# A change to a kernel

A Trainium2 kernel in Tile. Each change is traced through the code before it is run; then its result is given, and at the end why.

## The inputs

From the reference program:

~~~python
D_MODEL = 1024
BATCH = 1
SEQ = 512
DEPTH = 2
GRID_W = 64
N_MIXERS = 4
GROUP_WIDTH = D_MODEL // N_MIXERS
HEAD_DIM = 64
Q_BLOCK = 128
EPS = 1e-6
NA_HEADS = GROUP_WIDTH // HEAD_DIM
NA_WIN_ROWS = 8
NA_WIN_COLS = 16
DIFF_HEADS = GROUP_WIDTH // HEAD_DIM
DIFF_QK_DIM = HEAD_DIM // 2
DIFF_V_DIM = HEAD_DIM
GQA_HEADS = GROUP_WIDTH // HEAD_DIM
GQA_KV_HEADS = GQA_HEADS // 2
ROPE_THETA = 10000.0
MLA_HEADS = GROUP_WIDTH // HEAD_DIM
MLA_Q_LORA = GROUP_WIDTH
MLA_KV_LORA = GROUP_WIDTH // 2
MLA_NOPE_DIM = HEAD_DIM
MLA_ROPE_DIM = HEAD_DIM // 2
MLA_V_DIM = HEAD_DIM
D_FF = -(-8 * D_MODEL // (3 * 256)) * 256
IN_SIZES = (
    NA_HEADS * HEAD_DIM, NA_HEADS * HEAD_DIM, NA_HEADS * HEAD_DIM,
    DIFF_HEADS * 2 * DIFF_QK_DIM, DIFF_HEADS * 2 * DIFF_QK_DIM, DIFF_HEADS * DIFF_V_DIM,
    GQA_HEADS * HEAD_DIM, GQA_KV_HEADS * HEAD_DIM, GQA_KV_HEADS * HEAD_DIM,
    MLA_Q_LORA, MLA_KV_LORA, MLA_ROPE_DIM,
)
IN_WIDTH = sum(IN_SIZES)
def setup_inputs(seed: int = 0) -> dict:
    key = jax.random.key(seed)
    ks = jax.random.split(key, 21)
    def normal(k, shape, scale):
        return scale * jax.random.normal(k, shape, jnp.float32)
    def gain(k, shape):
        return 1.0 + normal(k, shape, 0.05)
    return {
        "x": normal(ks[0], (BATCH, SEQ, D_MODEL), 1.0),
        "pre_mix_norm": gain(ks[1], (DEPTH, D_MODEL)),
        "w_in": normal(ks[2], (DEPTH, D_MODEL, IN_WIDTH), D_MODEL ** -0.5),
        "na_rel_bias": normal(ks[3], (DEPTH, NA_HEADS, 2 * NA_WIN_ROWS - 1, 2 * NA_WIN_COLS - 1), 0.1),
        "diff_lambda_q1": normal(ks[4], (DEPTH, DIFF_QK_DIM), 0.1),
        "diff_lambda_k1": normal(ks[5], (DEPTH, DIFF_QK_DIM), 0.1),
        "diff_lambda_q2": normal(ks[6], (DEPTH, DIFF_QK_DIM), 0.1),
        "diff_lambda_k2": normal(ks[7], (DEPTH, DIFF_QK_DIM), 0.1),
        "diff_subln": gain(ks[8], (DEPTH, DIFF_V_DIM)),
        "gqa_q_norm": gain(ks[9], (DEPTH, HEAD_DIM)),
        "gqa_k_norm": gain(ks[10], (DEPTH, HEAD_DIM)),
        "mla_q_norm": gain(ks[11], (DEPTH, MLA_Q_LORA)),
        "mla_kv_norm": gain(ks[12], (DEPTH, MLA_KV_LORA)),
        "mla_w_uq": normal(ks[13], (DEPTH, MLA_Q_LORA, MLA_HEADS * (MLA_NOPE_DIM + MLA_ROPE_DIM)), MLA_Q_LORA ** -0.5),
        "mla_w_ukv": normal(ks[14], (DEPTH, MLA_KV_LORA, MLA_HEADS * (MLA_NOPE_DIM + MLA_V_DIM)), MLA_KV_LORA ** -0.5),
        "w_o": normal(ks[15], (DEPTH, MIX_WIDTH, D_MODEL), MIX_WIDTH ** -0.5),
        "post_mix_norm": gain(ks[16], (DEPTH, D_MODEL)),
        "pre_ffn_norm": gain(ks[17], (DEPTH, D_MODEL)),
        "ffn_w_gate_up": normal(ks[18], (DEPTH, D_MODEL, 2 * D_FF), D_MODEL ** -0.5),
        "ffn_w_down": normal(ks[19], (DEPTH, D_FF, D_MODEL), D_FF ** -0.5),
        "post_ffn_norm": gain(ks[20], (DEPTH, D_MODEL)),
    }
def setup_inputs(seed=0):
    import zlib
    import numpy as np
    out = dict(_drawn_inputs(seed))
    spreads = {}
    factors = {'na_rel_bias': 3.024,
     'diff_lambda_q2': 15.057,
     'gqa_q_norm': 8.0,
     'gqa_k_norm': 8.0,
     'mla_q_norm': 7.344,
     'mla_kv_norm': 4.343,
     'diff_lambda_q1': 2.822}
    for name, (base, spread) in spreads.items():
        noise = np.random.default_rng([zlib.crc32(name.encode()), seed]).standard_normal(out[name].shape)
        drawn = base * np.exp(spread * noise) if base else spread * noise
        out[name] = __import__('jax').numpy.asarray(drawn.astype(out[name].dtype))
    for name, factor in factors.items():
        out[name] = (out[name] * factor).astype(out[name].dtype)
    return out
~~~

## The kernel

This version passes the check below.

~~~python
import math
from contextlib import ExitStack
import concourse.bass as bass
import concourse.tile as tile
from concourse import mybir
from concourse.masks import make_identity
from concourse._compat import with_exitstack
F32 = mybir.dt.float32
F32R = mybir.dt.float32r
AF = mybir.ActivationFunctionType
ALU = mybir.AluOpType
AX = mybir.AxisListType
P = 128
S = 512
D = 1024
DEPTH = 2
EPS = 1e-6
NT = S // P
ND = D // P
NF = 2816 // P
CH = 1024
ATTN_SCALE = 64 ** -0.5
DIFF_SCALE = 32 ** -0.5
MLA_SCALE = 96 ** -0.5
@with_exitstack
def encoder_kernel(
    ctx: ExitStack,
    tc: tile.TileContext,
    x, win_f, win_v, win_g, win_m, wuq, wukv, wo, wgu, wdn, nrm, natab, alibi,
    gqw, mlw, subw, lamv, cosg, sing, cosk, sink, cosq, sinq, out,
):
    nc = tc.nc
    V, A, G, PE, SP = nc.vector, nc.scalar, nc.gpsimd, nc.tensor, nc.sync
    const = ctx.enter_context(tc.tile_pool(name="const", bufs=1))
    wp = ctx.enter_context(tc.tile_pool(name="wp", bufs=1))
    gp = ctx.enter_context(tc.tile_pool(name="gp", bufs=1))
    sm = ctx.enter_context(tc.tile_pool(name="sm", bufs=1))
    ps = ctx.enter_context(tc.tile_pool(name="ps", bufs=1, space=bass.MemoryType.PSUM))
    PSB = {"mm": 2, "sc": 3, "tp": 2, "av": 1}
    def bank(tag):
        return ps.tile([P, 512], F32, name=f"ps_{tag}", tag=tag, bufs=PSB[tag])
    def small(n, tag, bufs=8):
        return sm.tile([P, n], F32, name=tag, tag=tag, bufs=bufs)
    ident = const.tile([P, P], F32, name="ident")
    make_identity(nc, ident)
    mhalf = const.tile([P, 8], F32, name="mhalf")
    V.memset(mhalf, -0.5)
    bones = const.tile([P, 2], F32, name="bones")
    V.memset(bones, 0.0)
    V.memset(bones[0:64, 0:1], 1.0)
    V.memset(bones[64:128, 1:2], 1.0)
    cosg_t = const.tile([P, NT, 64], F32, name="cosg_t")
    sing_t = const.tile([P, NT, 64], F32, name="sing_t")
    cosk_t = const.tile([P, NT, 32], F32, name="cosk_t")
    sink_t = const.tile([P, NT, 32], F32, name="sink_t")
    xs = gp.tile([P, NT, D], F32, name="xs")
    for t in range(NT):
        SP.dma_start(xs[:, t, :], x[:, t, :])
    def load_norm(l, j):
        w = gp.tile([P, D], F32, name="nw", tag="nw", bufs=1)
        SP.dma_start(w, nrm[l, j])
        return w
    wcnt = [0]
    def load_w(src, n, lo_eng="v"):
        raw = wp.tile([P, CH], F32, name="raw", tag="raw", bufs=3)
        hi = wp.tile([P, CH], F32R, name="whi", tag="whi", bufs=4)
        lo = wp.tile([P, CH], F32R, name="wlo", tag="wlo", bufs=4)
        SP.dma_start(raw[:, :n], src)
        A.activation(hi[:, :n], raw[:, :n], AF.Copy)
        e = G if lo_eng == "g" else V
        e.tensor_tensor(lo[:, :n], raw[:, :n], hi[:, :n].bitcast(F32), ALU.subtract)
        return hi, lo
    def rstd_from(ss, n, inv):
        r = small(n, "rs")
        V.tensor_scalar(r, ss, inv, EPS, ALU.mult, ALU.add)
        o = small(n, "rstd")
        G.tensor_tensor(o, r, mhalf[:, :n], ALU.pow)
        return o
    def split(dst_hi, dst_lo, src, scale=None):
        if scale is None:
            A.activation(dst_hi, src, AF.Copy)
            V.tensor_tensor(dst_lo, src, dst_hi.bitcast(F32), ALU.subtract)
        else:
            A.activation(dst_hi, src, AF.Copy if isinstance(scale, float) else AF.Identity, scale=scale)
            V.scalar_tensor_tensor(dst_lo, src, scale, dst_hi.bitcast(F32), ALU.mult, ALU.subtract)
    def mm3(o, lh, ll, rh, rl, start, stop):
        PE.matmul(o, lh, rh, start=start, stop=False)
        PE.matmul(o, ll, rh, start=False, stop=False)
        PE.matmul(o, lh, rl, start=False, stop=stop)
    def prenorm_tile(t, w, hT_h, hT_l, wk):
        ss = small(1, "ss")
        junk = wk.tile([P, D], F32, name="junk", tag="junk", bufs=1)
        A.activation(junk, xs[:, t, :], AF.Square, accum_out=ss)
        r = rstd_from(ss, 1, 1.0 / D)
        xn = wk.tile([P, D], F32, name="xn", tag="xn", bufs=1)
        V.scalar_tensor_tensor(xn, xs[:, t, :], r, w, ALU.mult, ALU.mult)
        for g in range(2):
            tp = bank("tp")
            for j in range(4):
                d = 4 * g + j
                PE.transpose(tp[:, j * P:(j + 1) * P], xn[:, d * P:(d + 1) * P], ident)
            tv = tp.rearrange("p (j q) -> p j q", j=4)
            split(hT_h[:, 4 * g:4 * g + 4, t * P:(t + 1) * P],
                  hT_l[:, 4 * g:4 * g + 4, t * P:(t + 1) * P], tv)
    def postnorm_tile(t, halves, w, tmp):
        ss = small(2, "ss2")
        for h in range(2):
            junk = tmp()
            A.activation(junk, halves[h], AF.Square, accum_out=ss[:, h:h + 1])
        st = small(1, "sst")
        V.tensor_tensor(st, ss[:, 0:1], ss[:, 1:2], ALU.add)
        r = rstd_from(st, 1, 1.0 / D)
        for h in range(2):
            sl = slice(h * 512, (h + 1) * 512)
            u = tmp()
            V.scalar_tensor_tensor(u, halves[h], r, w[:, sl], ALU.mult, ALU.mult)
            V.tensor_tensor(xs[:, t, sl], xs[:, t, sl], u, ALU.add)
    def new_hT():
        h = gp.tile([P, ND, S], F32R, name="hT_h", tag="hT_h")
        lo = gp.tile([P, ND, S], F32R, name="hT_l", tag="hT_l")
        return h, lo
    SP.dma_start(cosg_t, cosg)
    SP.dma_start(sing_t, sing)
    SP.dma_start(cosk_t, cosk)
    SP.dma_start(sink_t, sink)
    def mixers(l, hT_h, hT_l, ap):
        done = set()
        def stk():
            return ap.tile([P, S], F32R, name="stk", tag="stk", bufs=14)
        def tmp():
            return ap.tile([P, S], F32, name="tmp", tag="tmp", bufs=2)
        def new_mix():
            return ap.tile([P, S], F32, name="mix", tag="mix", bufs=ND)
        def new_p():
            return ap.tile([P, S], F32, name="p", tag="p", bufs=8)
        def new_v():
            return ap.tile([P, NT, P], F32R, name="v", tag="v", bufs=8)
        def new_tab():
            return ap.tile([P, CH], F32, name="tab", tag="tab", bufs=2)
        def proj_feat(src):
            hi, lo = load_w(src, 1024, "g")
            o = bank("mm")
            for d in range(ND):
                sl = slice(d * P, (d + 1) * P)
                mm3(o, hi[:, sl], lo[:, sl], hT_h[:, d, :], hT_l[:, d, :], d == 0, d == ND - 1)
                if d % 2 == 1:
                    yield 1.3
            return o
        def load_tok(src, n):
            return [load_w(src[c], 2 * n, "g") for c in range(4)]
        def proj_tok(ws, n, t):
            o = bank("mm")
            for d in range(ND):
                hi, lo = ws[d // 2]
                sl = slice((d % 2) * n, (d % 2) * n + n)
                tt = slice(t * P, (t + 1) * P)
                mm3(o[:, :n], hT_h[:, d, tt], hT_l[:, d, tt], hi[:, sl], lo[:, sl], d == 0, d == ND - 1)
                if d % 2 == 1:
                    yield 1.3
            return o
        def hl(src, scale=None):
            h, lo = stk(), stk()
            split(h, lo, src, scale)
            return h, lo
        def cp(dst, src):
            SP.dma_start(dst.bitcast(F32), src.bitcast(F32))
        def put_v(tiles, t, src):
            for j, vt in enumerate(tiles):
                s_ = src[:, j * 64:(j + 1) * 64]
                A.activation(vt[:, t, 0:64], s_, AF.Copy)
                V.tensor_tensor(vt[:, t, 64:128], s_, vt[:, t, 0:64].bitcast(F32), ALU.subtract)
        def pair_q(o, scale):
            h, lo = hl(o, scale)
            qa, qb = stk(), stk()
            cp(qa[0:64, :], h[0:64, :])
            cp(qa[64:128, :], lo[0:64, :])
            cp(qb[0:64, :], h[64:128, :])
            cp(qb[64:128, :], lo[64:128, :])
            return qa, qb
        def pair_k(o):
            h, lo = hl(o)
            res = []
            for b in range(2):
                kh, kl = stk(), stk()
                for c in range(2):
                    cp(kh[c * 64:c * 64 + 64, :], h[b * 64:b * 64 + 64, :])
                    cp(kl[c * 64:c * 64 + 64, :], lo[b * 64:b * 64 + 64, :])
                res.append((kh, kl))
            return res
        lambda_init = 0.8 - 0.6 * math.exp(-0.3 * l)
        lv = tmp()
        SP.dma_start(lv[:, 0:P], lamv[l])
        lm = small(64, "lm", 1)
        V.tensor_tensor(lm[:, 0:32], lv[:, 0:32], lv[:, 32:64], ALU.mult)
        V.tensor_tensor(lm[:, 32:64], lv[:, 64:96], lv[:, 96:128], ALU.mult)
        ls = small(2, "ls", 1)
        V.tensor_reduce(ls, lm.rearrange("p (a b) -> p a b", a=2), AX.X, ALU.add)
        le = small(2, "le", 1)
        A.activation(le, ls, AF.Exp)
        nlam = small(1, "nlam", 1)
        V.tensor_tensor(nlam, le[:, 1:2], le[:, 0:1], ALU.subtract)
        V.tensor_scalar(nlam, nlam, -lambda_init, None, ALU.add)
        sw = small(1, "sw", 1)
        SP.dma_start(sw, subw[l])
        V.tensor_scalar(sw, sw, 1.0 - lambda_init, None, ALU.mult)
        gw = ap.tile([P, P], F32, name="gw", tag="gw", bufs=1)
        SP.dma_start(gw, gqw[l])
        mw = small(3, "mw", 1)
        SP.dma_start(mw, mlw[l])
        vts = [None] * ND * 2
        Q = {}
        K = {}
        def proj_stream():
            def diff_stacks(pr):
                o = yield from proj_feat(win_f[l, 2 * pr])
                h, lo = hl(o, DIFF_SCALE)
                qs = []
                for j in range(4):
                    q = stk()
                    for c, s_ in enumerate((h, h, lo, lo)):
                        cp(q[32 * c:32 * c + 32, :], s_[32 * j:32 * j + 32, :])
                    qs.append(q)
                o = yield from proj_feat(win_f[l, 2 * pr + 1])
                h, lo = hl(o)
                ks = []
                for j in range(4):
                    k = stk()
                    for c, s_ in enumerate((h, lo, h, lo)):
                        cp(k[32 * c:32 * c + 32, :], s_[32 * j:32 * j + 32, :])
                    ks.append(k)
                for hh in range(2):
                    Q["df", 2 * pr + hh] = qs[2 * hh:2 * hh + 2]
                    K["df", 2 * pr + hh] = ks[2 * hh:2 * hh + 2]
                done.add(f"df{pr}")
            yield from diff_stacks(0)
            ws = load_tok(win_v[l], 512)
            for j in range(8):
                vts[j] = new_v()
            for t in range(NT):
                o = yield from proj_tok(ws, 512, t)
                put_v(vts[0:8], t, o)
            done.add("v")
            yield from diff_stacks(1)
            for pr in range(2):
                o = yield from proj_feat(win_f[l, 4 + 2 * pr])
                qs = pair_q(o, ATTN_SCALE)
                o = yield from proj_feat(win_f[l, 5 + 2 * pr])
                ks = pair_k(o)
                for hh in range(2):
                    Q["na", 2 * pr + hh] = qs[hh]
                    K["na", 2 * pr + hh] = ks[hh]
                done.add(f"na{pr}")
            ws = load_tok(win_m[l], 416)
            kr = tmp().rearrange("p (t c) -> p t c", t=NT)
            G.memset(kr[:, :, 0:64], 0.0)
            cn = [new_mix().rearrange("p (t c) -> p t c", t=NT) for _ in range(3)]
            for t in range(NT):
                o = yield from proj_tok(ws, 416, t)
                jk = tmp()
                ss = small(2, "mss")
                A.activation(jk[:, 0:256], o[:, 0:256], AF.Square, accum_out=ss[:, 0:1])
                A.activation(jk[:, 256:384], o[:, 256:384], AF.Square, accum_out=ss[:, 1:2])
                V.tensor_scalar(ss[:, 0:1], ss[:, 0:1], 0.5, None, ALU.mult)
                r = rstd_from(ss, 2, 1.0 / 128)
                for j in range(3):
                    V.tensor_scalar(cn[j][:, t, :], o[:, j * P:(j + 1) * P], r[:, j // 2:j // 2 + 1], None, ALU.mult)
                ks_ = small(32, "kst", 2)
                V.tensor_tensor(kr[:, t, 64:96], o[:, 384:416], cosk_t[:, t, :], ALU.mult)
                V.tensor_tensor(ks_[:, 0:16], o[:, 400:416], sink_t[:, t, 0:16], ALU.mult)
                V.tensor_tensor(ks_[:, 16:32], o[:, 384:400], sink_t[:, t, 16:32], ALU.mult)
                V.tensor_tensor(kr[:, t, 64:96], kr[:, t, 64:96], ks_, ALU.add)
            cT = []
            for j in range(3):
                tp = bank("tp")
                for t in range(NT):
                    PE.transpose(tp[:, t * P:(t + 1) * P], cn[j][:, t, :], ident)
                h, lo = stk(), stk()
                split(h, lo, tp, mw[:, j:j + 1])
                cT.append((h, lo))
                yield 0.5
            tp = bank("tp")
            for t in range(NT):
                PE.transpose(tp[0:96, t * P:(t + 1) * P], kr[:, t, 0:96], ident)
            krs = stk()
            split(krs[64:96, :], krs[96:128, :], tp[64:96, :])
            uh, ul = load_w(wuq[l], 1024, "g")
            kh_, kl_ = load_w(wukv[l], 512, "g")
            yield 0.5
            def proj_q(m):
                o = bank("mm")
                for j in range(2):
                    sl = slice((j * 4 + m) * P, (j * 4 + m + 1) * P)
                    mm3(o, uh[:, sl], ul[:, sl], cT[j][0], cT[j][1], j == 0, j == 1)
                return o
            co, si = new_mix(), new_mix()
            SP.dma_start(co, cosq)
            SP.dma_start(si, sinq)
            o1 = proj_q(2)
            o2 = proj_q(3)
            V.scalar_tensor_tensor(co, o1, MLA_SCALE, co, ALU.mult, ALU.mult)
            V.scalar_tensor_tensor(si, o2, MLA_SCALE, si, ALU.mult, ALU.mult)
            V.tensor_tensor(co, co, si, ALU.add)
            yield 2.6
            qr = hl(co)
            for j in range(4):
                vts[12 + j] = new_v()
            for t in range(NT):
                o = bank("mm")
                tt = slice(t * P, (t + 1) * P)
                mm3(o[:, :256], cT[2][0][:, tt], cT[2][1][:, tt], kh_[:, 256:512], kl_[:, 256:512], True, True)
                put_v(vts[12:16], t, o)
                yield 0.35
            for pr in range(2):
                qn = hl(proj_q(pr), MLA_SCALE)
                o = bank("mm")
                sl = slice(pr * P, (pr + 1) * P)
                mm3(o, kh_[:, sl], kl_[:, sl], cT[2][0], cT[2][1], True, True)
                kn = hl(o)
                for hh in range(2):
                    b = slice(64 * hh, 64 * hh + 64)
                    b2 = slice(64 * pr + 32 * hh, 64 * pr + 32 * hh + 32)
                    s4 = [stk() for _ in range(4)]
                    for i in range(2):
                        cp(s4[i][0:64, :], qn[i][b, :])
                        cp(s4[i][64:96, :], qr[i][b2, :])
                        cp(s4[2 + i][0:64, :], kn[i][b, :])
                        cp(s4[2 + i][64:96, :], krs[64 + 32 * i:96 + 32 * i, :])
                    Q["ml", 2 * pr + hh] = s4[0:2]
                    K["ml", 2 * pr + hh] = s4[2:4]
                done.add(f"ml{pr}")
                yield 2.0
            ws = load_tok(win_g[l], 512)
            for j in range(2):
                vts[8 + j] = new_v()
            qk = [new_mix().rearrange("p (t c) -> p t c", t=NT) for _ in range(3)]
            for t in range(NT):
                o = yield from proj_tok(ws, 512, t)
                jk = tmp()
                A.activation(jk[:, 0:384], o[:, 0:384], AF.Square)
                ss = small(6, "gss")
                V.tensor_reduce(ss, jk[:, 0:384].rearrange("p (a b) -> p a b", a=6), AX.X, ALU.add)
                r = rstd_from(ss, 6, 1.0 / 64)
                nf = tmp()[:, 0:384]
                n = nf.rearrange("p (a b) -> p a b", a=6)
                V.tensor_tensor(n, o[:, 0:384].rearrange("p (a b) -> p a b", a=6),
                                r.rearrange("p (a b) -> p a b", b=1).broadcast_to([P, 6, 64]), ALU.mult)
                put_v(vts[8:10], t, o[:, 384:512])
                for a, b, c in ((0, 4, 0), (4, 6, 64)):
                    wb = gw[:, c:c + 64].rearrange("p (a b) -> p a b", a=1).broadcast_to([P, b - a, 64])
                    G.tensor_tensor(n[:, a:b, :], n[:, a:b, :], wb, ALU.mult)
                for j in range(3):
                    cb = cosg_t[:, t, :].rearrange("p (a b) -> p a b", a=1).broadcast_to([P, 2, 64])
                    G.tensor_tensor(qk[j][:, t, :].rearrange("p (a b) -> p a b", a=2), n[:, 2 * j:2 * j + 2, :], cb, ALU.mult)
                rt = tmp()[:, 0:384].rearrange("p (a b) -> p a b", a=6)
                for a in range(2):
                    for b in range(2):
                        d0 = a * 32 + b * 16
                        s0 = a * 32 + (1 - b) * 16
                        sb_ = sing_t[:, t, d0:d0 + 16].rearrange("p (a b) -> p a b", a=1).broadcast_to([P, 6, 16])
                        V.tensor_tensor(rt[:, :, d0:d0 + 16], n[:, :, s0:s0 + 16], sb_, ALU.mult)
                for j in range(3):
                    dst = qk[j][:, t, :].rearrange("p (a b) -> p a b", a=2)
                    V.tensor_tensor(dst, dst, rt[:, 2 * j:2 * j + 2, :], ALU.add)
            def tposed(j):
                tp = bank("tp")
                for t in range(NT):
                    PE.transpose(tp[:, t * P:(t + 1) * P], qk[j][:, t, :], ident)
                return tp
            ks = pair_k(tposed(2))
            yield 0.5
            for pr in range(2):
                qs = pair_q(tposed(pr), ATTN_SCALE)
                for hh in range(2):
                    Q["gq", 2 * pr + hh] = qs[hh]
                    K["gq", 2 * pr + hh] = ks[pr]
                done.add(f"gq{pr}")
                yield 0.5
        stream = proj_stream()
        def pump(us):
            while us > 0:
                try:
                    us -= next(stream)
                except StopIteration:
                    return
        def need(key):
            while key not in done:
                next(stream)
        def softmax_raw(o, bias, dst):
            if bias is None:
                nm = small(1, "nm")
                V.tensor_reduce(nm, o, AX.X, ALU.max, negate=True)
                src = o
            else:
                src = ap.tile([P, S], F32, name="s", tag="s", bufs=2)
                mx = small(1, "mx")
                V.tensor_tensor_reduce(src, o, bias, 1.0, -3.0e38, ALU.add, ALU.max, accum_out=mx)
                nm = small(1, "nm")
                V.tensor_scalar(nm, mx, -1.0, None, ALU.mult)
            den = small(1, "den")
            A.activation(dst, src, AF.Exp, bias=nm, accum_out=den)
            r = small(1, "rden")
            V.reciprocal(r, den)
            return r
        def soft_step(hd, qt):
            kind, i = hd["key"]
            q, k = Q[hd["key"]], K[hd["key"]]
            tt = slice(qt * P, (qt + 1) * P)
            p1 = new_p()
            hd["p"].append(p1)
            if kind == "df":
                p2 = ap.tile([P, S], F32, name="p2", tag="p2", bufs=1)
                rs = []
                for s_, p in ((0, p1), (1, p2)):
                    o = bank("sc")
                    PE.matmul(o, q[s_][:, tt], k[s_], start=True, stop=True)
                    rs.append(softmax_raw(o, hd["tab"][:, 384 - P * qt:896 - P * qt], p))
                lr = small(1, "lr")
                V.tensor_tensor(lr, rs[1], nlam, ALU.mult)
                G.tensor_scalar(p2, p2, lr, 1.0, ALU.mult, ALU.mult)
                V.scalar_tensor_tensor(p1, p1, rs[0], p2, ALU.mult, ALU.add)
                return
            o = bank("sc")
            b = None
            if kind == "ml":
                mm3(o, q[0][0:96, tt], q[1][0:96, tt], k[0][0:96, :], k[1][0:96, :], True, True)
            else:
                PE.matmul(o, q[:, tt], k[0], start=True, stop=False)
                PE.matmul(o, q[:, tt], k[1], start=False, stop=True)
                if kind == "na":
                    b = hd["tab"][:, (7 - 2 * qt) * 64:(7 - 2 * qt) * 64 + S]
            r = softmax_raw(o, b, p1)
            G.tensor_scalar(p1, p1, r, 1.0, ALU.mult, ALU.mult)
        def tp_step(hd, kt):
            tp = bank("tp")
            for qt in range(NT):
                PE.transpose(tp[:, qt * P:(qt + 1) * P], hd["p"][qt][:, kt * P:(kt + 1) * P], ident)
            ph = ap.tile([P, S], F32R, name="pTh", tag="pTh", bufs=2)
            pl = ap.tile([P, S], F32R, name="pTl", tag="pTl", bufs=2)
            split(ph, pl, tp)
            hd["pT"].append((ph, pl))
        def av_step(hd, kt):
            if kt == 0:
                hd["av"] = bank("av")
            ph, pl = hd["pT"][kt]
            PE.matmul(hd["av"], hd["v"][:, kt, :], ph, start=(kt == 0), stop=False)
            PE.matmul(hd["av"], hd["v"][:, kt, :], pl, start=False, stop=(kt == NT - 1))
        def fin_step(hd):
            up = ap.tile([64, S], F32, name="avu", tag="avu", bufs=1)
            A.activation(up, hd["av"][64:128, :], AF.Copy)
            hf = hd["half"] * 64
            V.tensor_tensor(mix[hd["e"]][hf:hf + 64, :], hd["av"][0:64, :], up, ALU.add)
            if hd["key"][0] == "df" and hd["half"] == 1:
                subln(mix[hd["e"]])
        def subln(m):
            sq = tmp()
            A.activation(sq, m, AF.Square)
            o = bank("tp")
            for qt in range(NT):
                PE.matmul(o[:, 2 * qt:2 * qt + 2], sq[:, qt * P:(qt + 1) * P], bones, start=True, stop=True)
            r = rstd_from(o[:, 0:8], 8, 1.0 / 64)
            rv = tmp()
            V.tensor_copy(rv.rearrange("p (a d) -> p a d", a=8),
                          r.rearrange("p (a b) -> p a b", b=1).broadcast_to([P, 8, 64]))
            o2 = bank("tp")
            for qt in range(NT):
                PE.transpose(o2[:, qt * P:(qt + 1) * P], rv[:, qt * P:(qt + 1) * P], ident)
            V.scalar_tensor_tensor(m, m, sw, o2, ALU.mult, ALU.mult)
        heads = []
        for kind, e0, v0, rate in (("df", 2, 4, 2.0), ("na", 0, 0, 1.6), ("ml", 6, 12, 1.3), ("gq", 4, 8, 0)):
            for i in range(4):
                heads.append(dict(key=(kind, i), e=e0 + i // 2, half=i % 2, p=[], pT=[], rate=rate,
                                  vi=v0 + (i // 2 if kind == "gq" else i)))
        mix = [None] * ND
        prev = prev2 = None
        for hd in heads + [None, None]:
            if hd is not None:
                kind, i = hd["key"]
                need(f"{kind}{i // 2}")
                if hd["half"] == 0:
                    mix[hd["e"]] = new_mix()
                if kind in ("df", "na"):
                    hd["tab"] = new_tab()
                    if kind == "df":
                        SP.dma_start(hd["tab"][:, :896], alibi[i])
                    else:
                        SP.dma_start(hd["tab"], natab[l, i])
            if prev is not None and prev["key"] == ("df", 0):
                need("v")
            for i in range(NT):
                if hd is not None:
                    soft_step(hd, i)
                if prev2 is not None and i == 0:
                    av_step(prev2, NT - 1)
                    fin_step(prev2)
                if prev is not None:
                    if i == 0:
                        prev["v"] = vts[prev["vi"]]
                    tp_step(prev, i)
                    if i > 0:
                        av_step(prev, i - 1)
                if hd is not None:
                    pump(5.0 if prev is None else hd["rate"])
            prev2, prev = prev, hd
        return mix, new_p
    E_ORDER = [2, 3, 0, 1, 6, 7, 4, 5]
    def out_proj(l, mix, tmp):
        w = load_norm(l, 1)
        mh, ml = new_hT()
        for e in E_ORDER:
            A.activation(mh[:, e, :], mix[e], AF.Copy)
            G.tensor_tensor(ml[:, e, :], mix[e], mh[:, e, :].bitcast(F32), ALU.subtract)
        y0 = [tmp() for _ in range(NT)]
        for h in range(2):
            ws = [load_w(wo[l, h, c], 1024) for c in range(4)]
            for t in range(NT):
                o = bank("mm")
                tt = slice(t * P, (t + 1) * P)
                for i, e in enumerate(E_ORDER):
                    hi, lo = ws[i // 2]
                    sl = slice((i % 2) * 512, (i % 2) * 512 + 512)
                    mm3(o, mh[:, e, tt], ml[:, e, tt], hi[:, sl], lo[:, sl], i == 0, i == ND - 1)
                if h == 0:
                    A.activation(y0[t], o, AF.Copy)
                else:
                    postnorm_tile(t, [y0[t], o], w, tmp)
    def ffn(l, fp):
        w = load_norm(l, 2)
        hT_h, hT_l = new_hT()
        for t in range(NT):
            prenorm_tile(t, w, hT_h, hT_l, fp)
        ah = fp.tile([P, NF, S], F32R, name="ah", tag="ah", bufs=1)
        al = fp.tile([P, NF, S], F32R, name="al", tag="al", bufs=1)
        for f in range(NF):
            o2 = []
            for j, tag in ((0, "mm"), (1, "sc")):
                hi, lo = load_w(wgu[l, f, j], 1024)
                o = bank(tag)
                for d in range(ND):
                    sl = slice(d * P, (d + 1) * P)
                    mm3(o, hi[:, sl], lo[:, sl], hT_h[:, d, :], hT_l[:, d, :], d == 0, d == ND - 1)
                o2.append(o)
            sg = fp.tile([P, S], F32, name="sg", tag="sg", bufs=2)
            A.activation(sg, o2[0], AF.Silu)
            V.tensor_tensor(sg, sg, o2[1], ALU.mult)
            A.activation(ah[:, f, :], sg, AF.Copy)
            G.tensor_tensor(al[:, f, :], sg, ah[:, f, :].bitcast(F32), ALU.subtract)
        w = load_norm(l, 3)
        acc = [[bank("tp"), bank("tp")], [bank("av"), bank("sc")], [bank("sc"), bank("sc")], [bank("mm"), bank("mm")]]
        LAST = 4
        def dn(f, t, wt):
            hi, lo = wt
            tt = slice(t * P, (t + 1) * P)
            for h in range(2):
                sl = slice(h * 512, (h + 1) * 512)
                mm3(acc[t][h], ah[:, f, tt], al[:, f, tt], hi[:, sl], lo[:, sl], f == 0, f == NF - 1)
        for f in range(NF - LAST):
            wt = load_w(wdn[l, f], 1024)
            for t in range(NT):
                dn(f, t, wt)
        wts = [load_w(wdn[l, f], 1024) for f in range(NF - LAST, NF)]
        for t in range(NT):
            for i in range(LAST):
                dn(NF - LAST + i, t, wts[i])
            postnorm_tile(t, acc[t], w, lambda: fp.tile([P, S], F32, name="pu", tag="pu", bufs=2))
            if l == DEPTH - 1:
                SP.dma_start(out[t * P:(t + 1) * P, :], xs[:, t, :])
    for l in range(DEPTH):
        with tc.tile_pool(name=f"pn{l}", bufs=1) as pn:
            w = load_norm(l, 0)
            hT_h, hT_l = new_hT()
            for t in range(NT):
                prenorm_tile(t, w, hT_h, hT_l, pn)
        with tc.tile_pool(name=f"ap{l}", bufs=1) as ap:
            mix, tmp = mixers(l, hT_h, hT_l, ap)
            out_proj(l, mix, tmp)
        with tc.tile_pool(name=f"fp{l}", bufs=1) as fp:
            ffn(l, fp)
_INS = ["x", "win_f", "win_v", "win_g", "win_m", "wuq", "wukv", "wo", "wgu", "wdn", "nrm", "natab", "alibi",
        "gqw", "mlw", "subw", "lamv", "cosg", "sing", "cosk", "sink", "cosq", "sinq"]
_OUTS = [((512, 1024), "float32")]
def _rope_tables(pos, d):
    import numpy as np
    inv = (np.float32(10000.0) ** (-np.arange(0, d, 2, dtype=np.float32) / np.float32(d))).astype(np.float32)
    ang = pos.astype(np.float32)[:, None] * inv[None, :]
    c, s = np.cos(ang), np.sin(ang)
    return np.concatenate([c, c], 1), np.concatenate([-s, s], 1)
def _layout(inp):
    import numpy as np
    a = {k: np.asarray(v) for k, v in inp.items()}
    r = {}
    r["x"] = a["x"].reshape(NT, P, D).transpose(1, 0, 2)
    wi = a["w_in"].reshape(DEPTH, ND, P, 2464)
    def feat(c0):
        return wi[:, :, :, c0:c0 + P].transpose(0, 2, 1, 3).reshape(DEPTH, P, ND * P)
    def tok(cols):
        w = wi[:, :, :, cols]
        n = w.shape[-1]
        return w.reshape(DEPTH, 4, 2, P, n).transpose(0, 1, 3, 2, 4).reshape(DEPTH, 4, P, 2 * n)
    r["win_f"] = np.stack([feat(c) for c in (768, 1024, 896, 1152, 0, 256, 128, 384)], 1)
    r["win_v"] = tok(np.r_[512:768, 1280:1536])
    r["win_g"] = tok(np.r_[1536:2048])
    r["win_m"] = tok(np.r_[2048:2464])
    cols = [h * 96 + np.arange(64) for h in range(4)]
    cols += [h * 96 + 64 + np.arange(32) for h in range(4)]
    cols += [h * 96 + 64 + np.r_[16:32, 0:16] for h in range(4)]
    r["wuq"] = a["mla_w_uq"][:, :, np.concatenate(cols)].reshape(DEPTH, 2, P, 512).transpose(0, 2, 1, 3).reshape(DEPTH, P, 1024)
    cols = [h * 128 + np.arange(64) for h in range(4)] + [h * 128 + 64 + np.arange(64) for h in range(4)]
    r["wukv"] = a["mla_w_ukv"][:, :, np.concatenate(cols)]
    order = [2, 3, 0, 1, 6, 7, 4, 5]
    w = a["w_o"].reshape(DEPTH, ND, P, 2, 512)[:, order]
    r["wo"] = w.reshape(DEPTH, 4, 2, P, 2, 512).transpose(0, 4, 1, 3, 2, 5).reshape(DEPTH, 2, 4, P, 1024)
    w = a["ffn_w_gate_up"].reshape(DEPTH, ND, P, 2, NF, P)
    r["wgu"] = w.transpose(0, 4, 3, 2, 1, 5).reshape(DEPTH, NF, 2, P, ND * P)
    r["wdn"] = a["ffn_w_down"].reshape(DEPTH, NF, P, D)
    n = np.stack([a["pre_mix_norm"], a["post_mix_norm"], a["pre_ffn_norm"], a["post_ffn_norm"]], 1)
    r["nrm"] = np.broadcast_to(n[:, :, None, :], (DEPTH, 4, P, D))
    rb = a["na_rel_bias"]
    c = np.arange(64)
    c2 = np.arange(64)
    st = np.clip(c - 8, 0, 48)[:, None]
    inw = (c2[None, :] >= st) & (c2[None, :] < st + 16)
    idx = np.where(inw, c2[None, :] - c[:, None] + 15, 31)
    rbp = np.concatenate([rb, np.full(rb.shape[:-1] + (1,), -1.0e30, np.float32)], -1)
    t = rbp[:, :, :, idx].transpose(0, 1, 3, 2, 4).reshape(DEPTH, 4, 64, 960)
    nt = np.zeros((DEPTH, 4, P, 1024), np.float32)
    nt[:, :, :64, :960] = t
    nt[:, :, 64:, 64:] = t
    r["natab"] = nt
    j = np.arange(896)[None, :] - 384
    dist = np.abs(np.arange(P)[:, None] - j).astype(np.float32)
    slopes = np.asarray([2.0 ** (-8.0 * (i + 1) / 4) for i in range(4)], np.float32)
    r["alibi"] = -slopes[:, None, None] * dist[None]
    g = np.concatenate([a["gqa_q_norm"], a["gqa_k_norm"]], 1)
    r["gqw"] = np.broadcast_to(g[:, None, :], (DEPTH, P, P))
    r["mlw"] = np.concatenate([a["mla_q_norm"].reshape(DEPTH, 2, P), a["mla_kv_norm"][:, None]], 1).transpose(0, 2, 1)
    r["subw"] = np.tile(a["diff_subln"], (1, 2))[:, :, None]
    lv = np.concatenate([a["diff_lambda_q1"], a["diff_lambda_k1"], a["diff_lambda_q2"], a["diff_lambda_k2"]], 1)
    r["lamv"] = np.broadcast_to(lv[:, None, :], (DEPTH, P, P))
    pos = np.arange(S)
    cr, sr = _rope_tables(pos // 64, 32)
    cc, sc = _rope_tables(pos % 64, 32)
    tk = lambda v: v.reshape(NT, P, -1).transpose(1, 0, 2)
    r["cosg"] = tk(np.concatenate([cr, cc], 1))
    r["sing"] = tk(np.concatenate([sr, sc], 1))
    cp_, sp_ = _rope_tables(pos, 32)
    r["cosk"], r["sink"] = tk(cp_), tk(sp_)
    r["cosq"], r["sinq"] = np.tile(cp_.T, (4, 1)), np.tile(sp_.T, (4, 1))
    return r
def kernel(**inputs):
    import numpy as _np
    import concourse.bacc as _bacc
    import concourse.tile as _tile
    from concourse import mybir as _mybir
    from concourse.bass_utils import run_bass_kernel_spmd as _run
    laid = _layout(inputs)
    nc = _bacc.Bacc("TRN2", target_bir_lowering=False, num_devices=1)
    arrays, args = {}, []
    for name in _INS:
        a = _np.ascontiguousarray(laid[name], dtype=_np.float32)
        arrays[f"in_{name}_dram"] = a
        args.append(nc.dram_tensor(f"in_{name}_dram", a.shape, _mybir.dt.from_np(a.dtype), kind="ExternalInput").ap())
    for i, (shape, dtype) in enumerate(_OUTS):
        dt = _mybir.dt.from_np(_np.dtype(dtype))
        args.append(nc.dram_tensor(f"out_{i}_dram", shape, dt, kind="ExternalOutput").ap())
    with _tile.TileContext(nc) as tc:
        encoder_kernel(tc, *args)
    r = _run(nc, [arrays], core_ids=[0])
    return r.results[0]["out_0_dram"].reshape(1, 512, 1024)
~~~

## The check

Each version is built for the chip and then run in the instruction-level simulator with its race detector on. The run must end, and the outputs must be finite and agree with the reference within bounds. A version can fail by a data race, a semaphore race, a deadlock, NaN or inf, wrong values, a read of memory that it has not written, or a refusal by the build. The simulator fills memory that was never written with NaN and refuses most reads of bytes that still belong to an earlier tile. Tile gives a tile its slot at its first write; tiles of one tag take their slots in the order in which the code first writes them, while other ready work may be reordered; a deadlock over slots is found when the kernel is built. The race detector takes semaphore waits and drains, with what follows from them, as order. Queue order serves between TensorE's matmuls and transposes, except in the row-tile case below; on another engine it does not order a compute instruction's write after an earlier compute instruction's read, whatever the distance. It also counts as data races, when nothing orders them, two engines on one PSUM bank and 32-partition quadrant, reads included; two matmuls from different row tiles of one tiling mode into one bank and quadrant; and two Pool instructions in which different Q7 cores both read or both write the same 16 partitions, the cores being counted from each operand's start partition. A wait on an engine's compute instruction covers its earlier compute instructions. Most reads of SBUF or PSUM bytes last written under another tensor's name are refused, padding included.

## Change 1, to the kernel above

~~~diff
--- before.py
+++ after.py
@@ -232,7 +232,6 @@
                     Q["df", 2 * pr + hh] = qs[2 * hh:2 * hh + 2]
                     K["df", 2 * pr + hh] = ks[2 * hh:2 * hh + 2]
                 done.add(f"df{pr}")
-            yield from diff_stacks(0)
             ws = load_tok(win_v[l], 512)
             for j in range(8):
                 vts[j] = new_v()
@@ -240,6 +239,7 @@
                 o = yield from proj_tok(ws, 512, t)
                 put_v(vts[0:8], t, o)
             done.add("v")
+            yield from diff_stacks(0)
             yield from diff_stacks(1)
             for pr in range(2):
                 o = yield from proj_feat(win_f[l, 4 + 2 * pr])
@@ -332,7 +332,8 @@
             ws = load_tok(win_g[l], 512)
             for j in range(2):
                 vts[8 + j] = new_v()
-            qk = [new_mix().rearrange("p (t c) -> p t c", t=NT) for _ in range(3)]
+            qa_, qb_ = new_tab(), new_tab()
+            qk = [v_.rearrange("p (t c) -> p t c", t=NT) for v_ in (qa_[:, 0:S], qa_[:, S:2 * S], qb_[:, 0:S])]
             for t in range(NT):
                 o = yield from proj_tok(ws, 512, t)
                 jk = tmp()
@@ -484,8 +485,6 @@
                         SP.dma_start(hd["tab"][:, :896], alibi[i])
                     else:
                         SP.dma_start(hd["tab"], natab[l, i])
-            if prev is not None and prev["key"] == ("df", 0):
-                need("v")
             for i in range(NT):
                 if hd is not None:
                     soft_step(hd, i)
@@ -530,15 +529,30 @@
             prenorm_tile(t, w, hT_h, hT_l, fp)
         ah = fp.tile([P, NF, S], F32R, name="ah", tag="ah", bufs=1)
         al = fp.tile([P, NF, S], F32R, name="al", tag="al", bufs=1)
+        def gu_mm(o, wt, c0, c1):
+            hi, lo = wt
+            for d in range(ND):
+                sl = slice(d * P, (d + 1) * P)
+                mm3(o[:, c0:c1], hi[:, sl], lo[:, sl], hT_h[:, d, c0:c1], hT_l[:, d, c0:c1], d == 0, d == ND - 1)
+        first = []
+        for f in range(2):
+            for j, tag in ((0, "mm"), (1, "sc")):
+                wt = load_w(wgu[l, f, j], 1024)
+                o = bank(tag)
+                gu_mm(o, wt, 0, 256)
+                first.append((o, wt))
+        for o, wt in first:
+            gu_mm(o, wt, 256, 512)
         for f in range(NF):
-            o2 = []
-            for j, tag in ((0, "mm"), (1, "sc")):
-                hi, lo = load_w(wgu[l, f, j], 1024)
-                o = bank(tag)
-                for d in range(ND):
-                    sl = slice(d * P, (d + 1) * P)
-                    mm3(o, hi[:, sl], lo[:, sl], hT_h[:, d, :], hT_l[:, d, :], d == 0, d == ND - 1)
-                o2.append(o)
+            if f < 2:
+                o2 = [first[2 * f][0], first[2 * f + 1][0]]
+            else:
+                o2 = []
+                for j, tag in ((0, "mm"), (1, "sc")):
+                    wt = load_w(wgu[l, f, j], 1024)
+                    o = bank(tag)
+                    gu_mm(o, wt, 0, S)
+                    o2.append(o)
             sg = fp.tile([P, S], F32, name="sg", tag="sg", bufs=2)
             A.activation(sg, o2[0], AF.Silu)
             V.tensor_tensor(sg, sg, o2[1], ALU.mult)
@@ -547,10 +561,10 @@
         w = load_norm(l, 3)
         acc = [[bank("tp"), bank("tp")], [bank("av"), bank("sc")], [bank("sc"), bank("sc")], [bank("mm"), bank("mm")]]
         LAST = 4
-        def dn(f, t, wt):
+        def dn(f, t, wt, hs=(0, 1)):
             hi, lo = wt
             tt = slice(t * P, (t + 1) * P)
-            for h in range(2):
+            for h in hs:
                 sl = slice(h * 512, (h + 1) * 512)
                 mm3(acc[t][h], ah[:, f, tt], al[:, f, tt], hi[:, sl], lo[:, sl], f == 0, f == NF - 1)
         for f in range(NF - LAST):
@@ -559,8 +573,9 @@
                 dn(f, t, wt)
         wts = [load_w(wdn[l, f], 1024) for f in range(NF - LAST, NF)]
         for t in range(NT):
-            for i in range(LAST):
-                dn(NF - LAST + i, t, wts[i])
+            for h in range(2):
+                for i in range(LAST):
+                    dn(NF - LAST + i, t, wts[i], (h,))
             postnorm_tile(t, acc[t], w, lambda: fp.tile([P, S], F32, name="pu", tag="pu", bufs=2))
             if l == DEPTH - 1:
                 SP.dma_start(out[t * P:(t + 1) * P, :], xs[:, t, :])
~~~

### Trace

1. The diff, hunk by hunk.
 - `proj_stream`: `diff_stacks(0)` moves behind the V projection. It touches the order of `mm`, `raw` and `whi`/`wlo`.
 - `qk`: three `new_mix()` tiles become views of two `new_tab()` tiles (tag `tab`, bufs=2, [128,1024]).
 - Head loop: the `need("v")` for `("df", 0)` goes.
 - `ffn`: gate/up for f=0,1 runs in column halves 0:256 and 256:512, with two `mm` banks, two `sc` banks and four `whi`/`wlo` pairs held.
 - `dn` gains `hs`, and for each t the last four f run with h outside f.

2. Removed `need("v")`. Does a head read `vts` before it is filled? `need("df0")` at the first head now runs through `done.add("v")`, which precedes `diff_stacks(0)` in the generator. The names `vts[0:8]` are therefore bound, and that closes it.

3. The move changes how far the stream is ahead. Yields in the new order: v 1–16, df0 17–24, df1 25–32, na0 33–40, na1 41–48, `win_m` 49–64, cT 65–67, `load_w(wuq…)` 68, `co` 69, V for ml 70–73, ml pairs 74 and 75, `win_g` 76–91, tposed 92–94.
 - Head df0: `need` consumes 25, since the key is added on the way to yield 25. Four `pump(5.0)` of four yields each reach 41.
 - df1 at 2.0: two yields per pump, reaching 49. df2 reaches 57. df3 reaches 66 (its last pump takes 1.3+0.5+0.5).
 - na0 at 1.6: 67–69, then 70–74, then 75, then 76–77.
 - na1: 78–79, 80–81, 82–83, 84–85.
 In the old order head df0 ended at 25, so `win_g` began in na2, and its `qk` tiles shared no tag with the bias tables.

4. Where do the `tab` first writes fall? `qa_` and `qb_` are created just before yield 76, in head na0. Their first writes are the t=0 `G.tensor_tensor(qk[j][:, t, :]…` after yield 79, which run in head na1's second pump. By then `SP.dma_start(hd["tab"], natab[l, i])` has been emitted for na0 and na1, and not for na2. The code order is therefore …, na0, na1, qa_, qb_, na2, na3, over two slots. `qa_` takes the slot of na0 and `qb_` that of na1. The na2 table must come after both first writes, and needs one of them released, so `tposed` must have read `qk[2]`, or `qk[0]` and `qk[1]`. The question is whether the gq stage can finish without na2.

5. What gates the gq stage: `o = bank("mm")` in `proj_tok` (bufs=2). In code order `mm` serves `proj_q(2)`, `proj_q(3)`, four V tiles, `proj_q(0)`, kn of pair 0, `proj_q(1)`, kn of pair 1, then gq t=0. For gq t=0 to get a bank, `proj_q(0)` and the first kn must be read out by `hl`, which takes `stk` tiles.

6. Count `stk` (bufs=14). Each na pair leaves six tiles: one q and a (kh, kl) for each head. After df3, the pairs na0/na1 and na2/na3 hold 12. cT[0] makes 14. cT[1] needs two of the three tiles of na0. cT[2] needs the third, and a tile of na1 for its low part.
 Could that already jam through `tp` (bufs=2)? cT[2] and `krs` may hold both banks while `tp_step` of df3 waits, so the p slots of na1 stay busy. But releasing the q and k of na1 takes only its score matmuls: qt=0 and 1 are read out into the two `s` slots by `V.tensor_tensor_reduce`, which frees `sc` banks for qt=2 and 3. Its table can be loaded, as df3's slot is free. Thus na1's three tiles are released, and this place moves on.

7. After na1: six tiles of na2 and na3, six of cT, one `krs`, which is 13. `qr = hl(co)` takes h as the 14th, and lo has no slot.
 - cT[0] and cT[1] are still read by `proj_q(0)` and `proj_q(1)`, and cT[2] by both kn products. `proj_q(0)` and the first kn can fill the two `mm` banks, but their `qn` and `kn` tiles come after `qr` in the tag. `proj_q(1)` then has no bank, so no cT tile is released.
 - `krs` is read by the pair loop's `cp`, further on.
 - The only other owners are na2 and na3. `qr` lo therefore waits for na2's or na3's q and k.

8. Can na2's q and k be released without its table? Its four row tiles each take a `bank("sc")`, bufs=3. The reader of each is `V.tensor_tensor_reduce(src, o, bias, …)` with `bias` a slice of `hd["tab"]`. Without the table, qt=0, 1 and 2 fill all three banks and qt=3 cannot start, so the last accessor of q, kh and kl never runs. na3 comes after it in `sc` and in `tab`.

9. The circle: na2's table ← `qa_`/`qb_` written and one released ← gq projections ← an `mm` bank ← `qn` of pair 0 ← `qr` lo ← na2's `stk` release ← na2's score readers ← na2's table. Reordering other ready work does not break it, since each edge is a slot count, the code order of one tag or a read of data that must first be written. The old order had no such edge: `qk` sat in `mix`, and na2's table depended only on earlier tables.

10. The remaining places. In `ffn`, the second half's `start` clears the bank's written-bits but not its data, as the Trainium skill's PSUM page states. Columns 0:256 are already complete and are never added to again, so Silu reads whole sums. The four held weight pairs fit bufs=4, and f=2 loads only after uses already in the code. Two `mm` and two `sc` banks fit 2 and 3.

11. `dn` with `(h,)`: each `acc[t][h]` still sees f=18..21 in order, with stop at f=21, and `postnorm_tile` comes after both halves. Per-bank sums are unchanged.

12. Weighing. The FFN hunks and the removed `need` close. The tab reuse, together with the stream running 16 yields further ahead, puts `qa_` and `qb_` between the tables of na1 and na2 and closes a slot cycle on every schedule. The forecast is a deadlock over slots, met while the kernel is built, before any value is computed.

Verdict before the run: it deadlocks (chance of passing: 4 in 100).

### Result

The version deadlocked.

~~~text
DeadlockException: Deadlock detected!
Tile nw_3720 (needed by I-3721, InstDMACopy from kernel.py::61) is waiting for a slot of tag 'nw' (without tag= or offset=, a tile's tag is its name) of pool 'gp' (bufs=1); all of that tag's slots are held by nw_3372.
Tile hT_h_3374 (needed by I-3376, InstActivation from kernel.py::509) is waiting for a slot of tag 'hT_h' (without tag= or offset=, a tile's tag is its name) of pool 'gp' (bufs=1); all of that tag's slots are held by hT_h_99.
Tile whi_1951 (needed by I-1954, InstActivation from kernel.py::69) is waiting for a slot of tag 'whi' (without tag= or offset=, a tile's tag is its name) of pool 'wp' (bufs=4); all of that tag's slots are held by whi_1688, whi_1694, whi_1939, whi_1945.
Tile raw_3402 (needed by I-3405, InstDMACopy from kernel.py::68) is waiting for a slot of tag 'raw' (without tag= or offset=, a tile's tag is its name) of pool 'wp' (bufs=3); all of that tag's slots are held by raw_1950, raw_1956, raw_3396.
Tile stk_1747 (needed by I-1749, InstTensorTensor from kernel.py::82) is waiting for a slot of tag 'stk' (without tag= or offset=, a tile's tag is its name) of pool 'ap0' (bufs=14); all of that tag's slots are held by stk_1068, stk_1069, stk_1074, stk_1075, stk_1626, stk_1627, stk_1635, stk_1636, stk_1675, stk_1676, stk_1684, stk_1746, stk_949, stk_950.
Tile ps_sc_2355 (needed by I-2356, InstMatmult from kernel.py::428) is waiting for a slot of tag 'sc' of pool 'ps' (bufs=3); all of that tag's slots are held by ps_sc_2212, ps_sc_2252, ps_sc_2318.
Tile ps_mm_1870 (needed by I-1871, InstMatmult from kernel.py::87) is waiting for a slot of tag 'mm' of pool 'ps' (bufs=2); all of that tag's slots are held by ps_mm_1802, ps_mm_1813.
If the tiles on a line above must be live at the same time, raise bufs= for their tag or give some of them another tag.
  line 680, in kernel: with _tile.TileContext(nc) as tc:
~~~

## Trying a fix

Step 9 found it: stk_1747 is `qr` lo, ps_sc_2355 a fourth score bank, ps_mm_1870 a gq projection. The lead step 3 counts comes from `pump(5.0 if prev is None ...)`. A repair must drop those 16 yields; restoring only `new_mix()` would leave the early `tposed` banks.

~~~diff
--- before.py
+++ after.py
@@ -499,5 +499,5 @@
                         av_step(prev, i - 1)
                 if hd is not None:
-                    pump(5.0 if prev is None else hd["rate"])
+                    pump(0.0 if prev is None else hd["rate"])
             prev2, prev = prev, hd
         return mix, new_p
~~~

`need("df0")` alone reaches yield 25, where the passing kernel's first head ended. Later positions then match it: na1 ends at 65, na2 at 77, and `qk` is first written in na3's second pump, after the last table. `qa_` and `qb_` wait only for na2's and na3's score readers, which need nothing from the gq stage. The remaining risk is the FFN's two column groups per bank, whose starts need queue order; no error there has shown. Chance of passing: 85 in 100.

The patched version passed the check.

The run confirms that the patched order builds and passes, FFN hunks included, though no run tested those alone and none was on a chip. It cures the cycle and gives up the overlap of 16 yields with the first head. The lead does not come from `pump(5.0 ...)`, which the passing kernel has too: it comes from moving `diff_stacks(0)` behind the V projection, after which `need("df0")` consumes 25 yields where it consumed 9. The patch takes the lead back by dropping the first head's pumps. "`ps_mm_1870` a gq projection" is false: its number precedes the `win_g` loads, so it is likely `proj_q(1)`. "Must" overstates: holding the gq stage until na3's table is written would also break the cycle.

## Why change 1 failed

The rule that decides comes from the check: tiles of one tag are first written in code order. With `tab` at two slots, a table that follows `qa_` and `qb_` in the code cannot be loaded before both are written and one slot is released. Before the change `qk` sat in `mix`, so the tag `tab` held bias tables alone, and the gq stage began only in head na2. The message has no line for `tab`: that link is inferred from the code order and from the three score banks that stay held, while the lines for `stk`, `sc`, `mm` and `whi` show the rest.

On a chip. The build stops while the instructions are being ordered, so no program exists and nothing reaches a chip.

The trace in hindsight. Steps 3, 4, 7 and 8 decided it, and they hold. Recounted: 25+16=41, 49, 57, 66, then 77 after na0 and 85 after na1; `stk` is 6+6+1+1=14 with one more wanted.

Step 5 names only `mm` as the gate. The message adds `whi`, whose four holders are likely `uh`, `kh_` and two `win_g` loads. The result settles the doubt in step 6: cT[2] and `krs` got their slots.

In the patched version the counts after the first six heads are 25, 33, 41, 49, 57 and 65, then 77 after na2. Steps 10 and 11, on the FFN, were first run there, and that version passed with those hunks in place.

To carry over. When scratch tiles move onto a tag shared with another interleaved stream, run the stream's yields by hand to place each first write among that tag's tiles. Then check whether the scratch can be written and released without any tile queued behind it.
